# A change to a kernel

A Trainium2 kernel in Tile. Each change is traced through the code before it is run; then its result is given, and at the end why.

## The inputs

From the reference program:

~~~python
D_MODEL = 1024
BATCH = 1
SEQ = 1024
DEPTH = 1
DEC_BATCH = 1
DEC_SEQ = 32
PAST_LEN = 512
CHUNK = 64
WINDOW = 128
WIN_CHUNKS = WINDOW // CHUNK
HEAD_DIM = 64
N_HEADS = D_MODEL // HEAD_DIM
N_KV_HEADS = 4
GROUP = N_HEADS // N_KV_HEADS
Q_DIM = N_HEADS * HEAD_DIM
KV_DIM = N_KV_HEADS * HEAD_DIM
CONV_DIM = D_MODEL
CONV_WIDTH = 3
N_MEM = 256
MEM_HEADS = 4
MEM_HEAD_DIM = 64
MEM_DIM = MEM_HEADS * MEM_HEAD_DIM
D_FF = 4 * D_MODEL
EPS = 1e-6
ATTN_SCALE = HEAD_DIM ** -0.5
MEM_SCALE = MEM_HEAD_DIM ** -0.5
IN_COLS = Q_DIM + 2 * KV_DIM + 3 * CONV_DIM + 2 * D_MODEL
SPLITS = (Q_DIM, Q_DIM + KV_DIM, Q_DIM + 2 * KV_DIM, Q_DIM + 2 * KV_DIM + CONV_DIM,
          Q_DIM + 2 * KV_DIM + 2 * CONV_DIM, Q_DIM + 2 * KV_DIM + 3 * CONV_DIM,
          Q_DIM + 2 * KV_DIM + 3 * CONV_DIM + D_MODEL)
kernel_name = 'hybrid_chunk_stream_swa_sink_shortconv_step'
_drawn_inputs = setup_inputs
def setup_inputs(seed: int = 0) -> dict:
    key = jax.random.key(seed)
    ks = jax.random.split(key, 24)
    f32 = jnp.float32
    win_rows = min(WINDOW, PAST_LEN)
    def nrm(k, shape, scale):
        return jax.random.normal(k, shape, f32) * scale
    def gain(k, shape):
        return 1.0 + 0.05 * jax.random.normal(k, shape, f32)
    return {
        'x_prompt': nrm(ks[0], (BATCH, SEQ, D_MODEL), 1.0),
        'x_sample': nrm(ks[1], (DEC_BATCH, DEC_SEQ, D_MODEL), 1.0),
        'mem_prompt': nrm(ks[2], (BATCH, N_MEM, D_MODEL), 1.0),
        'cache_attn_k': nrm(ks[3], (DEPTH, DEC_BATCH, win_rows, N_KV_HEADS, HEAD_DIM), 1.0),
        'cache_attn_v': nrm(ks[4], (DEPTH, DEC_BATCH, win_rows, N_KV_HEADS, HEAD_DIM), 1.0),
        'state_conv': nrm(ks[5], (DEPTH, DEC_BATCH, CONV_WIDTH - 1, CONV_DIM), 1.0),
        'cache_mem_k': nrm(ks[6], (DEPTH, DEC_BATCH, N_MEM, MEM_HEADS, MEM_HEAD_DIM), 1.0),
        'cache_mem_v': nrm(ks[7], (DEPTH, DEC_BATCH, N_MEM, MEM_HEADS, MEM_HEAD_DIM), 1.0),
        'norm_mix_g': gain(ks[8], (DEPTH, D_MODEL)),
        'w_in': nrm(ks[9], (DEPTH, D_MODEL, IN_COLS), D_MODEL ** -0.5),
        'conv_w': nrm(ks[10], (DEPTH, CONV_WIDTH, CONV_DIM), CONV_WIDTH ** -0.5),
        'attn_sink': nrm(ks[11], (DEPTH, N_HEADS), 0.5),
        'w_attn_out': nrm(ks[12], (DEPTH, Q_DIM, D_MODEL), Q_DIM ** -0.5),
        'w_conv_out': nrm(ks[13], (DEPTH, CONV_DIM, D_MODEL), CONV_DIM ** -0.5),
        'w_mix_out': nrm(ks[14], (DEPTH, D_MODEL, D_MODEL), D_MODEL ** -0.5),
        'norm_cross_g': gain(ks[15], (DEPTH, D_MODEL)),
        'norm_mem_g': gain(ks[16], (DEPTH, D_MODEL)),
        'w_cq': nrm(ks[17], (DEPTH, D_MODEL, MEM_DIM), D_MODEL ** -0.5),
        'w_ckv': nrm(ks[18], (DEPTH, D_MODEL, 2 * MEM_DIM), D_MODEL ** -0.5),
        'w_co': nrm(ks[19], (DEPTH, MEM_DIM, D_MODEL), MEM_DIM ** -0.5),
        'norm_mlp_g': gain(ks[20], (DEPTH, D_MODEL)),
        'w_up': nrm(ks[21], (DEPTH, D_MODEL, D_FF), D_MODEL ** -0.5),
        'w_down': nrm(ks[22], (DEPTH, D_FF, D_MODEL), 0.5 * D_FF ** -0.5),
        'norm_final_g': gain(ks[23], (D_MODEL,)),
    }
def setup_inputs(seed=0):
    import zlib
    import numpy as np
    out = dict(_drawn_inputs(seed))
    spreads = {}
    factors = {'attn_sink': 6.201, 'norm_cross_g': 8.0}
    for name, (base, spread) in spreads.items():
        noise = np.random.default_rng([zlib.crc32(name.encode()), seed]).standard_normal(out[name].shape)
        drawn = base * np.exp(spread * noise) if base else spread * noise
        out[name] = __import__('jax').numpy.asarray(drawn.astype(out[name].dtype))
    for name, factor in factors.items():
        out[name] = (out[name] * factor).astype(out[name].dtype)
    return out
~~~

## The kernel

This version passes the check below. Parts that the changes do not touch are left out, as marked.

~~~python
from contextlib import ExitStack
import numpy as np
import concourse.bass as bass
import concourse.tile as tile
from concourse import mybir
from concourse._compat import with_exitstack
from concourse.masks import make_identity
F32 = mybir.dt.float32
F32R = mybir.dt.float32r
AF = mybir.ActivationFunctionType
ALU = mybir.AluOpType
AX = mybir.AxisListType
PSUM = bass.MemoryType.PSUM
DRAM = bass.MemoryType.DRAM
P = 128
D = 1024
NT = 1056
NPR = 1024
CH = [(0, 384), (384, 384), (768, 288)]
NF = 8
HT = 528
QT = 264
# ... lines 23 to 32 left out
def hybrid_step(ctx: ExitStack, tc: tile.TileContext, io):
    nc = tc.nc
    act, dve, pool_e, pe, sp = nc.scalar, nc.vector, nc.gpsimd, nc.tensor, nc.sync
    uid = [0]
    def nm(s):
        uid[0] += 1
        return f"{s}_{uid[0]}"
    def opened(name, **kw):
        cm = tc.tile_pool(name=name, **kw)
        return cm, cm.__enter__()
    def closed(cm):
        cm.__exit__(None, None, None)
    misc = ctx.enter_context(tc.tile_pool(name="misc", bufs=1))
    wp = ctx.enter_context(tc.tile_pool(name="wp", bufs=3))
    tp = ctx.enter_context(tc.tile_pool(name="tp", bufs=1))
    ps_cm, ps = opened("ps", bufs=1, space=PSUM)
    dram = ctx.enter_context(tc.tile_pool(name="dram", bufs=1, space=DRAM))
    ga_pool = ctx.enter_context(tc.tile_pool(name="ga", bufs=3))
    prm = misc.tile([P, NPARAM], F32, name="prm")
    ident = misc.tile([P, P], F32, name="ident")
    ones = misc.tile([P, 1], F32, name="ones")
    ones_r = misc.tile([P, P], F32R, name="ones_r")
    nsink = misc.tile([P, 20], F32, name="nsink")
    def col(j):
        return prm[:, j : j + 1]
    def spill(name):
# ... lines 59 to 65 stand in the diff
    UP = [(8 * g + i, 8 * g + i + 4) for g in range(4) for i in range(4)]
    usum_d = dram.tile([2, P, 2, 2, 512], F32, name="usum_d")
    gsum_d = dram.tile([7, P, 2, 2, 512], F32, name="gsum_d")
    a_d = spill("a_d")
    xs_d = {k: dram.tile([P, 4, 384], F32, name=f"xs_{k}") for k in ("n3", "b22", "n4")}
    mk_d = dram.tile([2, P, 256], F32, name="mk_d")
    mv_d = dram.tile([2, P, 256], F32, name="mv_d")
    def pin(ins):
        return tc.keep_in_program_order(ins)
# ... lines 75 to 77 left out
    def tmp(n, dt=F32):
        return tp.tile([P, n], dt, tag="ct", bufs=NCT, name=nm("ct"))
    def slot(pool, tag, n, dt=F32R, bufs=None):
        return pool.tile([P, n], dt, tag=tag, bufs=bufs, name=nm(tag))
    plan, worder, kept = [], [], {}
    def item(fn, *keys):
        plan.append((fn, keys))
        worder.extend(keys)
# ... lines 86 to 89 left out
    def split(hi, lo, src):
        act.copy(hi, src)
        dve.tensor_sub(lo, src, hi.bitcast(F32))
    def weight(key):
        name, *at = key
        if name in ("w_down", "w_sum"):
            q, j, t = at
            return (wsum_d if name == "w_sum" else io[name])[j, t, :, :, q].rearrange("i p c -> p i c")
        if name == "g_sum":
            return gsum_d[at[0]][:, at[1]].rearrange("p h c -> p (h c)")
        src = io[name]
        for j in at:
            src = src[j]
        return src
    fetched = []
    third = {}
    def fetch_w():
# ... lines 107 to 113 stand in the diff
        sp.dma_start(raw.rearrange("p (i c) -> p i c", i=4) if len(src.shape) == 3 else raw, src)
        fetched.append(raw)
    def issue_w():
        if not fetched:
            fetch_w()
        raw = fetched.pop(0)
        key = worder[wpos[0]]
        hi = wp.tile([P, 1024], F32R, tag="wh", name=nm("wh"))
        lo = wp.tile([P, 1024], F32R, tag="wl", name=nm("wl"))
        if kept.get(key) is not None:
            sp.dma_start(lo.bitcast(F32), kept[key])
            act.copy(hi, raw)
        else:
            split(hi, lo, raw)
            if key in kept:
                kept[key] = dram.tile([P, 1024], F32, name=nm("wl_d"))
# ... lines 130 to 132 left out
    def next_w(key):
        while len(ready) <= LOOK and wpos[0] < len(worder) and worder[wpos[0]] is not STOP:
            issue_w()
        k, w = ready.pop(0)
        assert k == key, (k, key)
        return w
    def run():
        for fn, keys in plan:
            fn(*[next_w(k) for k in keys])
        plan.clear()
    def gemm(out, w, acts):
        wh, wl = w
        for k, (hi, lo) in enumerate(acts):
            a = slice(k * P, k * P + P)
# ... lines 147 to 149 left out
    def gemm_tok(a, ws, acts, cols):
        for k in range(NF):
            wh, wl = ws[k // 4]
            s = slice((k % 4) * 256, (k % 4) * 256 + 256)
# ... lines 154 to 160 left out
    xacc = [None]
    def xacc_tile():
        xacc[0] = tp.tile([P, 1056], F32, tag="xacc", name=nm("xacc"))
        return xacc[0]
# ... lines 165 to 177 left out
    def stats_row(blocks, n, rcol):
        pr = ps.tile([P, n], F32, tag="pt", bufs=2, name=nm("pr"))
        dh, dl = tmp(n, F32R), tmp(n, F32R)
        for j, b in enumerate(blocks):
            s, r, eye = slice(j * P, b + P), rcol[:, j : j + 1], ident[:, j * P - b :]
            act.mul(dh[:, s], eye, r)
            dve.scalar_tensor_tensor(dl[:, s], eye, r, dh[:, s].bitcast(F32), op0=ALU.mult, op1=ALU.subtract)
# ... lines 185 to 187 left out
    def chunk_col(c):
        RC[c] = misc.tile([P, 3], F32, tag=f"rc{c}", name=nm("rc"))
        stats_col(accs[c], BLOCKS[c], RC[c])
    def chunk_row(c):
        n = CH[c][1]
        R[c] = misc.tile([P, n], F32, tag=f"R{c}", name=nm("R"))
        act.copy(R[c], stats_row(BLOCKS[c], n, RC[c]))
    def chunk_stats(c):
        chunk_col(c)
        chunk_row(c)
    def square_acc(x, f, c, on_pool=False):
        n = CH[c][1]
        if f == 0:
            accs[c] = [xacc[0][:, CH[c][0] : CH[c][0] + n]]
        acc = accs[c][0]
        sq = tmp(n) if f else acc
        if on_pool:
            pool_e.tensor_tensor(sq, x, x, op=ALU.mult)
        else:
            act.activation(sq, x, AF.Square)
        if f:
            pool_e.tensor_tensor(acc, acc, sq, op=ALU.add)
    def scaled_split(hi, lo, x, g, pinned=lambda x: x):
# ... lines 211 to 217 stand in the diff
    def raw_tile(dt=F32):
        return st.tile([P, NF * 384], dt, tag="raw", bufs=3, name=nm("raw"))
    xg = [[None] * NF for _ in CH]
    start_end = []
    def norm_x():
        pool_e.memset(ones, 1.0)
        act.copy(ones_r, ones.to_broadcast([P, P]))
# ... lines 225 to 228 left out
        def load_x():
            for c, (o, n) in enumerate(CH):
                raw = raw_tile()[:, : NF * n].rearrange("p (f t) -> p f t", f=NF)
                for h in range(4):
                    sp.dma_start(raw[:, 2 * h : 2 * h + 2], io[f"x{c}"][:, 2 * h : 2 * h + 2])
# ... lines 234 to 239 left out
                raws.append(raw)
# ... lines 241 to 244 left out
        def squares(c):
            n = CH[c][1]
            acc = st.tile([P, n], F32, tag="sum", bufs=2, name=nm("sum"))
            for f in range(NF):
                sq = st.tile([P, n], F32, tag="sq", bufs=2, name=nm("sq")) if f else acc
                (pin if c else lambda x: x)(act.activation(sq, raws[c][:, f], AF.Square))
# ... lines 251 to 263 left out
        kt = at_tile([P, NT], F32, "kt")
        ktt[0] = kt
        vs3 = {}
        def scaled(c):
            o, n = CH[c]
            chunk_row(c)
            k = kt[:, o : o + n]
            pool_e.tensor_tensor(k, k, R[c], op=ALU.mult)
            for j in range(3):
                v_scale(vs3[c, j], c, j)
        for c, (o, n) in enumerate(CH):
            a = acc_tile([P, n])
            gemm(a, wk, xg[c])
            act.copy(kt[:, o : o + n], a)
            if c < 2:
                parts(c + 1, range(NF), pin)
# ... lines 280 to 282 left out
            chunk_col(c)
# ... lines 284 to 343 left out
    def open_att():
        closed(st_cm)
        A["cm"], A["pool"] = opened("att", bufs=1, reuse_waits="tile", side="right")
        A["cvt"] = A["pool"].tile([P, NF, 4], F32, name="cvt")
    def at_tile(shape, dt, tag, bufs=1):
# ... lines 349 to 369 left out
        for at, e in extras:
# ... lines 371 to 410 left out
        hi = at_tile([P, NT], F32R, "KSh", 2)
        lo = at_tile([P, NT], F32R, "KSl", 2)
# ... lines 413 to 428 left out
    class Unit:
# ... lines 430 to 449 left out
            stl = at_tile([P, G, 257], F32, "S", 2)
# ... lines 451 to 483 left out
        def values(self):
# ... lines 485 to 490 left out
            c, at = (2, 256) if self.sample else (self.p // 3, (self.p % 3) * P)
# ... lines 492 to 547 left out
    def do_gate(to, extras=()):
# ... lines 549 to 569 left out
    PAIRS = range(1, NF)
    pieces = [("g", f, q) for f in PAIRS for q in range(2)]
    pieces += [(j, t, i) for j in range(4) for t in range(2) for i in range(4)]
    pieces += [("u", i, q) for i in range(2) for q in range(2)]
    def sum_tile(n):
        if n % 2:
            return xacc_tile()[:, :1024].rearrange("p (q c) -> p q c", q=4)
        return W["pool"].tile([P, 4, 256], F32, tag="ws", name=nm("ws"))
    def sum_step():
        old = W.pop("new", None)
        if pieces:
            at = pieces.pop(0)
            t = sum_tile(len(pieces))
            if at[0] in ("g", "u"):
                kind, f, q = at
# ... lines 585 to 591 left out
        if old:
            at, t = old
            for to, x, y in ((3, 2, 3), (2, 0, 2), (0, 0, 3), (1, 1, 0)):
                pin(pool_e.tensor_tensor(t[:, to], t[:, x], t[:, y], op=ALU.add))
            if at[0] in ("g", "u"):
                kind, f, q = at
# ... lines 598 to 609 left out
    for i, h in enumerate(hosts):
# ... lines 611 to 617 left out
        if i == 0:
            extras = [(0, pre.pop()), (2, units[0].turn)]
            first = units[0].values
# ... lines 621 to 634 left out
        item(lambda w, fn=fn, pre=pre: ([e() for e in pre], fn(w)), key)
    Y = {}
# ... lines 637 to 643 left out
        hi, lo = aop[c][k] = (yslot(c), yslot(c))
        pin(act.copy(hi, t))
        pin(dve.tensor_sub(lo, t, hi.bitcast(F32)))
    def open_top():
        Y["cm"], Y["top"] = opened("ytop", bufs=16, reuse_waits="tile", side="right")
    def open_y(*_):
        closed(A["cm"])
        closed(kv_cm)
        G["pool"] = ctx.enter_context(tc.tile_pool(name="gb", bufs=5, reuse_waits="tile", side="right"))
        for c in range(2):
            Y["cm", c], Y[c] = opened(f"ypool{c}", bufs=16, reuse_waits="tile", side="right")
# ... lines 655 to 657 left out
        for into, at, t, get in coming:
# ... lines 659 to 662 left out
        for into, at, src, cols, get in wanted[:n]:
# ... lines 664 to 683 left out
        for kind, c, f in (("b11", 0, k), ("b21", 0, k + 4), ("b12", 1, k), ("b22", 1, k + 4)):
# ... lines 685 to 687 left out
        for kind, c, f in (("b11", 0, k), ("b21", 0, k + 4), ("b12", 1, k), ("b22", 1, k + 4)):
# ... lines 689 to 692 left out
        hi, lo = gop[kind, k] = (slot(xpool, f"X{c}", 384), slot(xpool, f"X{c}", 384))
        pin(act.copy(hi, xq[kind]))
        pin(dve.tensor_sub(lo, xq[kind], hi.bitcast(F32)))
    def gx_sums(k):
        xq["n3"], xq["t2"] = (slot(G["pool"], f"Gb{c}", 384, F32) for c in range(2))
        pin(dve.tensor_sub(xq["n3"], xq["b12"], xq["b22"]))
        pin(dve.tensor_sub(xq["t2"], xq["b11"], xq["n3"]))
        xq["n1"], xq["n4"] = xq.pop("b12"), xq["b21"]
        pin(dve.tensor_sub(xq["n1"], xq["b11"], xq["n1"]))
        sp.dma_start(xs_d["n3"][:, k], xq["n3"])
        gx_split("b11", k, 0)
        gx_split("b21", k, 0)
    def gx_rest(k):
        pin(dve.tensor_sub(xq["n4"], xq["b21"], xq["t2"]))
        sp.dma_start(xs_d["n4"][:, k], xq["n4"])
        gx_split("t2", k, 1)
        gx_split("n1", k, 1)
    gx_steps = [lambda k=k, fn=fn: fn(k) for k in range(4) for fn in (gx_load, gx_norm, gx_sums, gx_rest)]
    def product(acc, w, half, acts, start):
        wh, wl = w
        for k, (hi, lo) in enumerate(acts):
            a = slice(512 * half + k * P, 512 * half + k * P + P)
# ... lines 715 to 717 left out
    def open_gates():
        closed(Y["cm"])
        Y["cm"], Y["top"] = opened("gtop", bufs=1, reuse_waits="tile", side="right")
        home = [lambda c=c: slot(G["pool"], f"Gb{c}", 384, F32) for c in range(2)]
        n4 = lambda: slot(Y["top"], "N4", 384, bufs=8)
        for kind, get in (("n3", lambda: yslot(1)), ("b22", lambda: yslot(1)), ("n4", n4)):
            wanted.extend((gop, (kind, k), xs_d[kind][:, k], home[k % 2], get) for k in range(4))
        wanted.extend((bcp[0], k, bc_d[0][:, k], 384, lambda: yslot(0)) for k in range(NF))
        pump(8)
    def close_gates():
        pump(0)
        assert not wanted
        closed(Y["cm"])
        closed(Y["cm", 1])
        open_top()
        Y["cm", 1], Y[1] = opened("ypool1", bufs=16, reuse_waits="tile", side="right")
# ... lines 734 to 748 left out
    def gate_pair(f):
        def take(key):
            k, w = ready.pop(0)
            assert k == key, (k, key)
# ... lines 753 to 759 left out
        la = {}
        def load_a(c):
            if (c, f) in sa:
                return
            la[c] = tmp(CH[c][1])
            sp.dma_start(la[c], a_d[c][:, f])
# ... lines 766 to 775 stand in the diff
        product(A, w1, 0, op("b11"), True)
        s1 = Y["top"].tile([P, 384], F32, tag="s1", name=nm("s1"))
        act.copy(s1, A)
        issue_w()
        if f < NF - 1:
            fetch_w()
        product(A, w1, 1, op("b21"), False)
        attended(0, into(tmp(384), A))
        pump(4 if f == 1 else 1)
        if (2, f) not in sa:
            a2 = gate_c2(w1)
            t = tmp(CH[2][1])
# ... lines 788 to 792 left out
        product(B, w4, 0, op("t2"), True)
        load_a(1)
        u2 = Y["top"].tile([P, 384], F32, tag="u2", name=nm("u2"))
# ... lines 796 to 799 left out
        product(C, w3, 1, op("n1"), True)
        v = Y["top"].tile([P, 384], F32, tag="v", name=nm("v"))
        dve.tensor_add(v, C, s1)
        product(B, w3, 0, op("n3"), False)
# ... lines 804 to 808 left out
        product(C, w4, 1, op("b22"), False)
        t = tmp(384)
# ... lines 811 to 815 left out
        product(B, w2, 1, op("n4"), False)
# ... lines 817 to 834 left out
    for f in range(NF):
# ... lines 836 to 838 left out
        else:
            extras += [(c, gx_steps.pop(0)) for c in range(3) if gx_steps]
        item(do_attn_out(f, extras), ("w_attn_out", f))
    assert not gx_steps
# ... lines 843 to 845 left out
        item(lambda f=f: gate_pair(f))
    item(close_gates)
    item(sum_step)
    m_cm = mpool = cr_cm = cr = None
    L, S = {}, {}
    def after_gates():
# ... lines 852 to 858 stand in the diff
    item(after_gates)
    mg = [[None] * NF for _ in CH]
    x1 = [[None] * NF for _ in CH]
    xc = [[None] * NF for _ in CH]
    def mslot(n):
        return mpool.tile([P, 384], F32R, tag="M", name=nm("M"))[:, :n]
    def gain_split(x, g, c):
        hi, lo = yslot(c), yslot(c)
        scaled_split(hi, lo, x, g)
        return hi, lo
    def do_conv_out(c, f):
        def fn(w):
            n = CH[c][1]
            t1 = tmp(n)
# ... lines 873 to 875 left out
            t = tmp(n)
            dve.tensor_mul(t, a, sg[c][f])
            (dve if f == NF - 1 else pool_e).tensor_tensor(t, t, t1, op=ALU.add)
# ... lines 879 to 881 left out
    def do_mix(c, f):
        def fn(w):
            n = CH[c][1]
            xt = tmp(n)
# ... lines 886 to 894 left out
    def mem_key(src, tag, bufs=1):
        t = cr.tile([P, 256], F32, tag="mkr", bufs=1, name=nm("mkr"))
        for e in range(2):
            sp.dma_start(t[64 * e : 64 * e + 64], src)
        hi = cr.tile([P, 256], F32R, tag=f"{tag}h", bufs=bufs, name=nm("mkh"))
        lo = cr.tile([P, 256], F32R, tag=f"{tag}l", bufs=bufs, name=nm("mkl"))
        split(hi, lo, t)
        return hi, lo
    def mem_val(src, tag):
        t = cr.tile([P, 256], F32, tag="mkr", bufs=1, name=nm("mvr"))
        sp.dma_start(t, src)
        v = cr.tile([P, 4, 2, 64], F32R, tag=tag, name=nm("mv"))
        s3 = t.rearrange("p (h d) -> p h d", h=4)
        act.copy(v[:, :, 0], s3)
# ... lines 909 to 916 left out
    qc, co = {}, [[None, None] for _ in CH]
    def do_cq(c, j):
        def fn(w):
# ... lines 920 to 922 left out
            t = tmp(n)
            dve.scalar_tensor_tensor(t, a, 0.125, R[c], op0=ALU.mult, op1=ALU.mult)
            for e in range(2):
                own, other = slice(64 * e, 64 * e + 64), slice(64 - 64 * e, 128 - 64 * e)
# ... lines 927 to 931 left out
    class Cross:
        def __init__(self, c, h):
            self.c, self.h, self.sample = c, h, h == 4
        def scores(self):
# ... lines 936 to 950 left out
            stl = cr.tile([P, G, 256], F32, tag="S", bufs=2, name=nm("S"))
            nmx, den, rec = (cr.tile([P, G], F32, tag=t, bufs=2, name=nm(t)) for t in ("nmx", "den", "rec"))
# ... lines 953 to 959 left out
        def turn(self):
            self.parts = []
            G = self.G
            for t in range(2):
# ... lines 964 to 967 left out
                ph = cr.tile([P, G, w], F32R, tag=f"PTh{t}", name=nm("PTh"))
                pl = cr.tile([P, G, w], F32R, tag=f"PTl{t}", name=nm("PTl"))
                split(ph, pl, pt[:, :, P - w :])
                self.parts.append((ph, pl))
        def values(self):
            c = self.c
            if co[c][0] is None:
                co[c] = [(yslot(c), yslot(c)) for _ in range(2)]
            vals = svals if self.sample else pvals
            o = ps.tile([P, P if self.sample else self.n], F32, tag="o", name=nm("o"))
            runs = [(h, slice(32 * h, 32 * h + 32)) for h in range(4)] if self.sample else [(self.h, slice(0, self.n))]
# ... lines 979 to 984 left out
            t = cr.tile([64, o.shape[-1]], F32, tag="tO", name=nm("tO"))
            act.copy(t, o[64:128])
            dve.tensor_add(t, o[0:64], t)
            for h, cols in runs:
                to = slice(256, 288) if self.sample else cols
                hi, lo = co[c][h // 2]
                rows = slice(64 * (h % 2), 64 * (h % 2) + 64)
                act.copy(hi[rows, to], t[:, cols])
                if h % 2 == 0:
                    dve.tensor_sub(lo[rows, to], t[:, cols], hi[rows, to].bitcast(F32))
                else:
                    h0 = cr.tile([64, cols.stop - cols.start], F32R, tag="h0", name=nm("h0"))
                    act.copy(h0, t[:, cols])
                    dve.tensor_sub(lo[rows, to], t[:, cols], h0.bitcast(F32))
    def do_co(c, half):
        def fn(w):
            n = CH[c][1]
            wh, wl = w
            fs = range(4 * half, 4 * half + 4)
            for f in fs:
                a = acc_tile([P, n])
                for k in range(2):
                    s = slice(((f % 4) * 2 + k) * P, ((f % 4) * 2 + k) * P + P)
                    hi, lo = co[c][k]
                    pe.matmul(a, wh[:, s], hi, start=(k == 0), stop=False)
                    pe.matmul(a, wh[:, s], lo, start=False, stop=False)
                    pe.matmul(a, wl[:, s], hi, start=False, stop=(k == 1))
                x = x1[c][f]
                dve.tensor_add(x, a, x)
                if c and f > 4:
                    sq = tmp(n)
                    act.activation(sq, x, AF.Square)
                    accs[c].append(sq)
                else:
                    square_acc(x, f, c)
# ... lines 1020 to 1031 stand in the diff
        closed(cr_cm)
        closed(Y["cm", 1])
        S["s"] = ctx.enter_context(tc.tile_pool(name="sums", bufs=8, reuse_waits="tile"))
# ... lines 1035 to 1047 stand in the diff
        nonlocal ps
        closed(Y["cm", 0])
        closed(ps_cm)
        S["b"] = ctx.enter_context(tc.tile_pool(name="b22", bufs=8, reuse_waits="tile", side="right"))
        L["cm2"], L["pool2"] = opened("late2", bufs=1, reuse_waits="tile", side="right")
        ps = ctx.enter_context(tc.tile_pool(name="ps2", bufs=1, space=PSUM, reuse_waits="tile"))
    def zslot(dt=F32R):
        return S["z"].tile([P, HT], dt, tag="Z", name=nm("Z"))
    def lslot(dt=F32):
        return S["l"].tile([P, HT], dt, tag="lt", name=nm("lt"))
    def lt():
# ... lines 1059 to 1081 stand in the diff
            act.copy(hi, t[:, :QT])
            pin(dve.tensor_sub(lo, t[:, :QT], hi.bitcast(F32)))
    def split_here(hi, lo):
        raw = lo.bitcast(F32)
        pin(act.copy(hi, raw))
        pin(dve.tensor_sub(lo, raw, hi.bitcast(F32)))
    def second_split(f):
        split_here(*xa[1][f])
# ... lines 1090 to 1092 left out
    def flush():
        for args in later:
            sp.dma_start(*args)
        later.clear()
    def up_one(i, q):
        def fn(w):
# ... lines 1099 to 1105 stand in the diff
            act.copy(s, a)
            put(quarter(s1_d[:, i], q), s)
            product(b, w, 1, xa[q][4:], True)
            dve.tensor_add(h, b, s)
            dve.scalar_tensor_tensor(h, h, 0.0, h, op0=ALU.max, op1=ALU.mult)
            put(quarter(op_d["b11"][:, i], q), h)
        return fn, ("w_up", UP[i][0])
    def up_two(i):
        held = []
        def first(w):
            flush()
            s = lslot()
            for q in range(2):
                a = acc_tile([P, QT])
                product(a, w, 0, xa[q][:4], True)
                act.copy(quarter(s, q), a)
# ... lines 1122 to 1124 left out
        def second():
            flush()
            w = held.pop()
            h = lslot()
            for q, a in enumerate(held):
                product(a, w, 1, xa[q][4:], False)
                act.activation(quarter(h, q), a, AF.Relu)
            act.activation(h, h, AF.Square)
            put(op_d["b11"][:, i], h)
        return [(first, ("w_up", UP[i][0])), (second,)]
    comb = {}
    def raw(kind, k):
        return comb[kind, k][1].bitcast(F32)
# ... lines 1138 to 1163 stand in the diff
    raws, wset = {}, {}
    def up_ready(i):
        raws[i] = [None, None]
        for w, tag in ((1, "s31"), (0, "s24")):
            t = L["pool"].tile([P, 1024], F32, tag=tag, name=nm(tag))
            sp.dma_start(t.rearrange("p (h c) -> p h c", h=2), usum_d[i][:, w])
            raws[i].append(t)
    def up_second(i):
        raws[i][1] = t = L["pool"].tile([P, 1024], F32, tag="wr2", bufs=2, name=nm("wr2"))
        sp.dma_start(t, io["w_up"][UP[i][1]])
    def up_fetch(i):
        r1 = wp.tile([P, 1024], F32, tag="wr", bufs=2, name=nm("wr"))
        r2 = L["pool"].tile([P, 1024], F32, tag="wr2", bufs=2, name=nm("wr2"))
# ... lines 1177 to 1179 left out
    def up_sums(i):
        r1, r2 = raws[i]
        a, b = slice(0, 512), slice(512, 1024)
        s31 = L["pool"].tile([P, 1024], F32, tag="s31", name=nm("s31"))
        s24 = L["pool"].tile([P, 1024], F32, tag="s24", name=nm("s24"))
        pool_e.tensor_tensor(s31[:, b], r2[:, a], r2[:, b], op=ALU.add)
        pool_e.tensor_tensor(s24[:, a], r1[:, a], s31[:, b], op=ALU.add)
        pool_e.tensor_tensor(s24[:, b], r1[:, b], s24[:, a], op=ALU.add)
        pool_e.tensor_tensor(s31[:, a], r1[:, a], r2[:, a], op=ALU.add)
        raws[i] += [s31, s24]
    def up_issue(i, which):
        if which == 3:
            hi, lo = (L["pool2"].tile([P, 1024], F32R, tag=t, name=nm(t)) for t in ("wh2", "wl2"))
        else:
            hi, lo = (wp.tile([P, 1024], F32R, tag=t, name=nm(t)) for t in ("wh", "wl"))
        split(hi, lo, raws[i][which - 1])
        wset[i, which] = (hi, lo)
    held, u2s = {}, {}
# ... lines 1198 to 1201 left out
    def doubled(banks, w, half, kind, start):
        for q, bank in enumerate(banks):
            product(bank, w, half, [tuple(quarter(x, q) for x in comb[kind, k]) for k in range(4)], start)
    def wide_tile():
        return ps.tile([P, 2, 512], F32, tag="acc2", bufs=3, name=nm("acc2"))
    def banks_of(t):
        return [t[:, q, :QT] for q in range(2)]
# ... lines 1209 to 1212 left out
    def up_t2(i):
        B[i] = wide_tile()
        doubled(banks_of(B[i]), wset[i, 4], 0, "t2", True)
        u = u2s[i] = lt()
        dve.tensor_sub(quarters(u), B[i][:, :, :QT], quarters(held[i][0]))
    def up_pair(i):
        last = i == len(UP) - 1
        s1, h11 = held[i]
        c = [ps.tile([P, 512], F32, tag="pt", bufs=2, name=nm("pc"))[:, :QT] for _ in range(2)]
        doubled(c, wset[i, 3], 1, "n1", True)
# ... lines 1223 to 1228 left out
        doubled(banks_of(B[i]), wset[i, 3], 0, "n3", False)
        h22 = lt()
        dve.tensor_sub(quarters(h22), B[i][:, :, :QT], quarters(s1))
# ... lines 1232 to 1234 left out
        put(op_d["b22"][:, i], h22)
        if i == 0:
            comb_split("b22")
# ... lines 1238 to 1248 left out
        doubled(c, wset[i, 4], 1, "b22", False)
        h12 = u2s.pop(i)
# ... lines 1251 to 1253 left out
        def sums():
            m3, m2 = lt(), lt()
            dve.tensor_sub(m3, h12, h22)
            put(op_d["n3"][:, i], m3)
            dve.tensor_sub(m2, h11, m3)
            put(op_d["t2"][:, i], m2)
            pool_e.tensor_tensor(h12, h11, h12, op=ALU.subtract)
            put(op_d["n1"][:, i], h12)
            return m2
        def more(m2):
# ... lines 1264 to 1271 stand in the diff
            pump2(4)
            issue_w()
        elif i == len(UP) - 2:
            wanted2.extend(("b11", k) for k in range(16))
            pump2(4)
        doubled(banks_of(B[i]), wset[i, 2], 1, "n4", False)
        h21 = s1
        dve.tensor_sub(quarters(h21), B[i][:, :, :QT], quarters(s1))
# ... lines 1280 to 1286 left out
    def worder_go():
        assert worder[wpos[0]] is STOP
# ... lines 1289 to 1291 left out
    KINDS = ["b11", "b21", "n4", "t2", "n3", "n1", "b22"]
    def dslots(kind, k):
        if KINDS.index(kind) % 2 == 0:
            tag = ("t2", "n1", "n3", "b22")[k // 4]
            pool = S["b" if tag == "b22" else "s"]
            return tuple(slot(pool, tag, HT) for _ in range(2))
        if k < 4:
            return tuple(slot(S["s"], "n4", HT) for _ in range(2))
        if k < 8:
            return tuple(zslot() for _ in range(2))
        if k < 11:
            return tuple(lslot(F32R) for _ in range(2))
        return tuple(slot(S["h"], "H", HT) for _ in range(2))
    def pump2(n):
        for hi, lo in coming2:
            split_here(hi, lo)
        coming2.clear()
        for kind, k in wanted2[:n]:
            hi, lo = dn[kind, k] = dslots(kind, k)
            sp.dma_start(lo.bitcast(F32), op_d[kind][:, k])
            coming2.append((hi, lo))
        del wanted2[:n]
    def open_down():
        flush()
        closed(L["cm"])
        closed(L["cm2"])
        S["h"] = ctx.enter_context(tc.tile_pool(name="hpool", bufs=10, reuse_waits="tile"))
    def cross_units(c):
        units = [Cross(c, h) for h in ([0, 1, 2, 3] if c < 2 else [4, 0, 1, 2, 3])]
        nu = len(units)
        for i in range(nu + 2):
            calls = []
            if i < nu:
                calls.append(units[i].scores)
            if 0 <= i - 2 < nu:
                calls.append(units[i - 2].values)
            if 0 <= i - 1 < nu:
                calls.append(units[i - 1].turn)
            yield ("call", calls)
    def cross_steps(c):
        steps = [("call", [mem_load if c == 0 else mem_load_s])]
        steps.append(("call", [lambda: chunk_stats(c)]))
        steps.append(("items", [(do_cq(c, j), ("w_cq", j)) for j in range(2)]))
        for i, step in enumerate(cross_units(c)):
            steps.append(step)
            if i < 4 - c:
                steps.append(("call", []))
        if c:
            steps.append(("call", []))
        steps.append(("items", [(do_co(c, 0), ("w_co", 0))]))
        steps.append(("items", [(do_co(c, 1), ("w_co", 1))]))
        if c == 0:
            steps.append(("call", [lambda: chunk_stats(c)]))
        return steps
    def beside(steps, fillers, late=()):
        for i, filler in enumerate(fillers):
            item(*filler)
            for x in [x for at, x in late if at == i]:
                item(lambda x=x: x())
            if steps:
                kind, what = steps.pop(0)
                for x in what:
                    if kind == "items":
# ... lines 1355 to 1361 left out
        ]
    for name, n in (("w_conv_out", NF), ("w_mix", NF), ("w_cq", 2), ("w_co", 2)):
        kept.update(((name, j), None) for j in range(1, n, 2))
    trunks = [trunk(c) for c in range(3)]
    trunks[0].insert(NF, trunks[1].pop(0))
    left = beside([], trunks[0], [(i, lambda: pump(2)) for i in range(NF)])
# ... lines 1368 to 1374 stand in the diff
    for i in range(3):
        fillers += [ones_q[i]] + mixes[2 * i + 2 : 2 * i + 4]
    opened_at = len(fillers) - 1
    fillers += ones_q[3:]
    for i in range(NQ, len(UP)):
        fillers += up_two(i)
    at = {}
    def then(i, *what):
        at.setdefault(i, []).extend(what)
    call = lambda fn, *args: lambda: item(lambda: fn(*args))
    assert len(left) == 1
    then(0, *[call(x) for x in left[0][1]], call(mem_load_s))
    then(1, call(chunk_stats, 1))
    then(2, *[lambda j=j: item(do_cq(1, j), ("w_cq", j)) for j in range(2)])
    for f in range(NF):
        then(2 + f, call(normed, 0, f))
    for i, (_, calls) in zip((3, 5, 7, 9, 11, 12), cross_units(1)):
        then(i, *[call(x) for x in calls])
    then(14, lambda: item(do_co(1, 0), ("w_co", 0)))
    then(15, lambda: item(do_co(1, 1), ("w_co", 1)))
    then(16, call(chunk_col, 1))
    then(17, call(chunk_row, 1))
    assert opened_at == 18
# ... lines 1398 to 1423 stand in the diff
        for x in at.get(i, []):
            x()
    worder.append(STOP)
    def up_start():
        open_second()
        up_load(0)
        up_issue(0, 4)
        second_b22()
        up_issue(0, 3)
# ... lines 1433 to 1439 stand in the diff
    item(open_down)
    SEGS = [
        [(0, slice(0, 264), 0, slice(0, 264)), (0, slice(264, 384), 1, slice(0, 120)), (1, slice(0, 144), 1, slice(120, 264))],
        [(1, slice(144, 384), 0, slice(0, 240)), (2, slice(0, 24), 0, slice(240, 264)), (2, slice(24, 288), 1, slice(0, 264))],
    ]
    done, ended = [0] * 3, {}
    def squares_of(c, x):
        if c == 2 and done[c] == NF - 1:
            sq = tmp(CH[c][1])
# ... lines 1449 to 1453 left out
    def to_x1(h, f, banks, add=True, last=False):
        for c, at, q, frm in SEGS[h]:
            if banks[q] is None:
                continue
            x, a = x1[c][f][:, at], banks[q][:, frm]
# ... lines 1459 to 1464 left out
    def part(banks, w, kind, t):
        wh, wl = w
        for q, a in enumerate(banks):
            if a is None:
                continue
            for k in range(8):
                hi, lo = (quarter(x, q) for x in dn[kind, 8 * t + k])
                s = slice(k * P, k * P + P)
# ... lines 1473 to 1478 left out
    def prod(kind, j, t, then, q=None):
        def fn(w):
            if t == 0:
                bank[j] = banks_for(q)
            part(bank[j], w, kind, t)
            if t == 1:
                for h, f, add, last in then:
                    to_x1(h, f + j, bank[j], add, last)
        return fn
    def final(c):
        chunk_stats(c)
        for f in range(NF):
            y = tmp(CH[c][1])
# ... lines 1492 to 1496 left out
    def final_last(c):
        turned = [wide_tile() for _ in range(3)]
# ... lines 1499 to 1506 left out
        chunk_col(c)
# ... lines 1508 to 1524 left out
    def stage(kind, w, then, q=None, each=None, more=None):
# ... lines 1526 to 1571 left out
def _biases():
# ... lines 1573 to 1582 left out
    new = np.where(np.arange(128) >= 96, np.arange(128) - 96, 0)
# ... lines 1584 to 1654 left out
~~~

## The check

Each version is built for the chip and then run in the instruction-level simulator with its race detector on. The run must end, and the outputs must be finite and agree with the reference within bounds. A version can fail by a data race, a semaphore race, a deadlock, NaN or inf, wrong values, a read of memory that it has not written, or a refusal by the build. The simulator fills memory that was never written with NaN and refuses most reads of bytes that still belong to an earlier tile. Tile gives a tile its slot at its first write; tiles of one tag take their slots in the order in which the code first writes them, while other ready work may be reordered; a deadlock over slots is found when the kernel is built.

## Change 1, to the kernel above

~~~diff
--- before.py
+++ after.py
@@ -59,7 +59,7 @@
         return [dram.tile([P, NF, n], F32, name=f"{name}{c}") for c, (_, n) in enumerate(CH)]
     ao_d = [[dram.tile([P, 2, n], F32, name=f"ao_d{c}_{kv}") for kv in range(KV)] for c, (_, n) in enumerate(CH)]
     bc_d, m1_d = spill("bc_d"), spill("m1_d")
-    xn_d = [dram.tile([P, NF, HT], F32, name=f"xn_d{h}") for h in range(2)]
+    xn_d = dram.tile([P, NF, NT], F32, name="xn_d")
     op_d = {k: dram.tile([P, 16, HT], F32, name=f"{k}_d") for k in ("b11", "b21", "b22", "n1", "n3", "t2", "n4")}
     s1_d = dram.tile([P, 16, HT], F32, name="s1_d")
     wsum_d = dram.tile([4, 2, 4, P, 4, 256], F32, name="wsum_d")
@@ -107,7 +107,7 @@
         if third:
             third["n"] += 1
         if third and third["n"] % 3 == 0:
-            raw = third["pool"].tile([P, 1024], F32, tag="wr3", name=nm("wr3"))
+            raw = W["pool"].tile([P, 4, 256], F32, tag="ws", name=nm("wr3")).rearrange("p q c -> p (q c)")
         else:
             raw = wp.tile([P, 1024], F32, tag="wr", bufs=2, name=nm("wr"))
         src = weight(worder[wpos[0] + len(fetched)])
@@ -211,7 +211,7 @@
         pinned(act.mul(hi, x, col(g)))
         pinned(dve.scalar_tensor_tensor(lo, x, col(g), hi.bitcast(F32), op0=ALU.mult, op1=ALU.subtract))
     W = {}
-    W["cm"], W["pool"] = opened("wsum", bufs=1, reuse_waits="tile")
+    W["pool"] = ctx.enter_context(tc.tile_pool(name="wsum", bufs=1, reuse_waits="tile"))
     x_cm, xpool = opened("xpool", bufs=16)
     kv_cm, kvp = opened("kv", bufs=1)
     st_cm, st = opened("start", bufs=1, side="right")
@@ -766,10 +766,9 @@
         op = lambda kind: [gop[kind, k] for k in range(4)]
         w1 = take(("w_in", 34 + f))
         if f == 1:
-            third.update(n=2, pool=Y["top"])
+            assert not pieces and "new" not in W
+            third["n"] = 2
             fetch_w()
-        if f == NF - 1:
-            third.clear()
         load_a(0)
         load_a(2)
         A, B, C = (acc_tile([P, 384]) for _ in range(3))
@@ -852,7 +851,6 @@
         nonlocal m_cm, mpool, cr_cm, cr
         assert not pieces and "new" not in W
         closed(x_cm)
-        closed(W["cm"])
         xacc_tile()
         m_cm, mpool = opened("mpool", bufs=18, reuse_waits="tile")
         cr_cm, cr = opened("cross", bufs=1, reuse_waits="tile", side="right")
@@ -1020,12 +1018,12 @@
         return fn
     def open_first():
         closed(m_cm)
-        S["l"] = ctx.enter_context(tc.tile_pool(name="first", bufs=6, reuse_waits="tile"))
+        S["l"] = ctx.enter_context(tc.tile_pool(name="first", bufs=4, reuse_waits="tile"))
         S["z"] = ctx.enter_context(tc.tile_pool(name="second", bufs=8, reuse_waits="tile"))
         for f in range(NF):
             z = zslot()
             xa[1][f] = (quarter(z, 0), quarter(z, 1))
-            sp.dma_start(xa[1][f][1].bitcast(F32)[:, : CH[0][1] - QT], xn_d[0][:, f, QT : CH[0][1]])
+            sp.dma_start(xa[1][f][1].bitcast(F32)[:, : CH[0][1] - QT], xn_d[:, f, QT : CH[0][1]])
         for name in ("w_cq", "w_co"):
             del kept[name, 1]
     def open_sums():
@@ -1035,13 +1033,13 @@
         for kind in ("t2", "n1", "n3", "n4"):
             for k in range(4):
                 comb[kind, k] = tuple(slot(S["s"], kind, HT) for _ in range(2))
-        n = CH[1][0] + CH[1][1] - HT
         for k in range(4):
-            sp.dma_start(raw("t2", k), xn_d[0][:, k])
-            sp.dma_start(raw("n1", k)[:, :n], xn_d[1][:, k, :n])
-            sp.dma_start(raw("n3", k)[:, :n], xn_d[1][:, k + 4, :n])
-            sp.dma_start(raw("n4", k), xn_d[0][:, k + 4])
+            sp.dma_start(raw("t2", k), xn_d[:, k, :HT])
+            sp.dma_start(raw("n1", k)[:, :HA], xn_d[:, k, HT : HT + HA])
+            sp.dma_start(raw("n3", k)[:, :HA], xn_d[:, k + 4, HT : HT + HA])
+            sp.dma_start(raw("n4", k), xn_d[:, k + 4, :HT])
     def open_late():
+        third.clear()
         closed(Y["cm"])
         L["cm"], L["pool"] = opened("late", bufs=1, reuse_waits="tile")
     def open_second():
@@ -1059,23 +1057,19 @@
         return zslot(F32)
     quarter = lambda t, q: t[:, QT * q : QT * q + QT]
     quarters = lambda t: t.rearrange("p (q t) -> p q t", q=2)
-    def in_halves(c):
-        o, n = CH[c]
-        for h in range(2):
-            a, b = max(o, HT * h), min(o + n, HT * h + HT)
-            if a < b:
-                yield h, slice(a - HT * h, b - HT * h), slice(a - o, b - o)
+    HA = CH[2][0] - HT
+    top = {}
     xa = [[None] * NF for _ in range(2)]
     def normed(c, f):
         t = tmp(CH[c][1])
         pin(dve.scalar_tensor_tensor(t, x1[c][f], col(G_MLP + f), R[c], op0=ALU.mult, op1=ALU.mult))
-        for h, to, at in in_halves(c):
-            if c < 2 or f > 3:
-                sp.dma_start(xn_d[h][:, f, to], t[:, at])
+        o, n = CH[c]
+        if c < 2 or f > 3:
+            sp.dma_start(xn_d[:, f, o : o + n], t)
         if c == 1:
             sp.dma_start(xa[1][f][1].bitcast(F32)[:, CH[0][1] - QT :], t[:, : HT - CH[1][0]])
         if c == 2:
-            sp.dma_start(raw("n1" if f < 4 else "n3", f % 4)[:, HT - CH[c][1] :], t)
+            top[f] = t
         if c == 0:
             hi, lo = (yslot(0)[:, :QT] for _ in range(2))
             xa[0][f] = (hi, lo)
@@ -1099,7 +1093,7 @@
             flush()
             a, b = (acc_tile([P, QT]) for _ in range(2))
             if q == 0 and i < 3:
-                s, h = (cr.tile([P, QT], F32, tag=t, bufs=2, name=nm(t)) for t in ("us", "uh"))
+                s, h = (cr.tile([P, QT], F32, tag=t, name=nm(t)) for t in ("us", "uh"))
             else:
                 s, h = lslot()[:, :QT], lslot()[:, :QT]
             product(a, w, 0, xa[q][:4], True)
@@ -1138,26 +1132,43 @@
     def second_b22():
         for k in range(4):
             comb["b22", k] = tuple(slot(S["b"], "b22", HT) for _ in range(2))
-            sp.dma_start(raw("b22", k), xn_d[1][:, k + 4])
-    t2s = {}
+            sp.dma_start(raw("b22", k), xn_d[:, k + 4, HT:])
+    def comb_part(kind, k, at, x):
+        hi, lo = comb[kind, k]
+        pin(act.copy(hi[:, at], x))
+        return lambda: pin(dve.tensor_sub(lo[:, at], x, hi[:, at].bitcast(F32)))
+    def sums_early(k):
+        at = slice(0, HA)
+        n3, t2, n1, n4 = (tmp(HA) for _ in range(4))
+        pin(dve.tensor_sub(n3, raw("n1", k)[:, at], raw("n3", k)[:, at]))
+        pin(dve.tensor_sub(t2, raw("t2", k)[:, at], n3))
+        pin(dve.tensor_sub(n1, raw("t2", k)[:, at], raw("n1", k)[:, at]))
+        pin(dve.tensor_sub(n4, raw("n4", k)[:, at], t2))
+        for low in [comb_part(kind, k, at, x) for kind, x in (("n3", n3), ("t2", t2), ("n1", n1), ("n4", n4))]:
+            low()
+    late = {}
+    LATE = slice(HA, HT)
+    def late_tiles():
+        n = HT - HA
+        x = xacc_tile()
+        tiles = [x[:, i * n : i * n + n] for i in range(3)]
+        tiles += [L["pool"].tile([P, n], F32, tag=f"late{i}", name=nm("late")) for i in range(3)]
+        late.update(((kind, k), tiles.pop(0)) for k in range(3) for kind in ("n3", "t2"))
     def sums_first(k):
-        if k == 1:
-            n3, n1 = (L["pool"].tile([P, 1024], F32, tag=t, name=nm(t))[:, :HT] for t in ("s31", "s24"))
-        else:
-            n3, n1 = xacc[0][:, :HT], xacc[0][:, HT:]
-        t2 = t2s[k] = L["pool"].tile([P, 1024], F32, tag="wr2", bufs=2, name=nm("t2"))[:, :HT]
-        pin(dve.tensor_sub(n3, raw("n1", k), raw("n3", k)))
-        sp.dma_start(raw("n3", k), n3)
-        pin(dve.tensor_sub(t2, raw("t2", k), n3))
-        pin(dve.tensor_sub(n1, raw("t2", k), raw("n1", k)))
-        sp.dma_start(raw("n1", k), n1)
-        pin(act.copy(comb["t2", k][0], t2))
+        if k == 3:
+            late.update(((kind, k), tmp(HT - HA)) for kind in ("n3", "t2"))
+        n3, t2 = late["n3", k], late["t2", k]
+        b12, b22 = top.pop(k), top.pop(k + 4)
+        pin(dve.tensor_sub(n3, b12, b22))
+        pin(dve.tensor_sub(t2, raw("t2", k)[:, LATE], n3))
+        pin(dve.tensor_sub(b12, raw("t2", k)[:, LATE], b12))
+        for low in [comb_part("t2", k, LATE, t2), comb_part("n1", k, LATE, b12)]:
+            low()
     def sums_then(k):
-        t2 = t2s.pop(k)
-        hi, lo = comb["t2", k]
-        pin(dve.tensor_sub(lo, t2, hi.bitcast(F32)))
-        pin(pool_e.tensor_tensor(t2, raw("n4", k), t2, op=ALU.subtract))
-        sp.dma_start(raw("n4", k), t2)
+        n3, t2 = late["n3", k], late["t2", k]
+        pin(dve.tensor_sub(t2, raw("n4", k)[:, LATE], t2))
+        for low in [comb_part("n3", k, LATE, n3), comb_part("n4", k, LATE, t2)]:
+            low()
     def comb_split(kind):
         for k in range(4):
             split_here(*comb[kind, k])
@@ -1264,8 +1275,6 @@
             m4 = h11
             pool_e.tensor_tensor(m4, h21, m2, op=ALU.subtract)
             put(op_d["n4"][:, i], m4)
-        if i == 0:
-            comb_split("n4")
         if not last:
             m2 = sums()
         if last:
@@ -1368,7 +1377,7 @@
     item(lambda: pump(0))
     left = beside(cross_steps(0), trunks[1])
     normeds = lambda c, at: [(at + f, lambda f=f: normed(c, f)) for f in range(NF)]
-    NQ = 6
+    NQ = 7
     ones_q = [up_one(i, q) for q in range(2) for i in range(NQ)]
     mixes = trunks[2][NF:]
     fillers = trunks[2][:NF] + mixes[:2]
@@ -1398,26 +1407,26 @@
     then(18, call(open_first))
     for f in range(NF):
         then(19 + f // 4, call(normed, 1, f))
-        then(21, call(second_split, f))
+        then(22, call(second_split, f))
     then(19, call(chunk_col, 2))
     then(20, call(chunk_row, 2))
     then(21, lambda: item(do_cq(2, 0), ("w_cq", 0)))
     then(22, lambda: item(do_cq(2, 1), ("w_cq", 1)))
-    for i, (_, calls) in zip((23, 24, 26, 27, 29, 30, 31), cross_units(2)):
+    for i, (_, calls) in zip((23, 25, 26, 28, 29, 31, 32), cross_units(2)):
         then(i, *[call(x) for x in calls])
-    then(32, call(open_sums))
-    then(33, lambda: item(do_co(2, 0), ("w_co", 0)))
-    then(34, lambda: item(do_co(2, 1), ("w_co", 1)))
-    then(35, call(open_late), call(chunk_col, 2))
-    then(36, call(chunk_row, 2))
-    then(37, call(xacc_tile))
-    for f in (0, 4, 1, 5, 2, 6, 3, 7):
-        then(37, call(normed, 2, f))
+    then(33, call(open_sums))
+    then(34, lambda: item(do_co(2, 0), ("w_co", 0)))
+    then(35, lambda: item(do_co(2, 1), ("w_co", 1)))
     for k in range(4):
-        then(39 + k, call(sums_first, k), *([call(sums_then, k - 1)] if k else []))
+        then(34 + k, call(sums_early, k))
+    then(36, call(open_late), call(chunk_col, 2))
+    then(37, call(chunk_row, 2))
+    then(38, call(late_tiles))
+    for k in range(4):
+        then(38 + k, call(normed, 2, k), call(normed, 2, k + 4), call(sums_first, k))
+        then(43 + k, call(sums_then, k))
     then(41, call(up_ready, 0))
-    then(43, call(sums_then, 3), call(up_second, 0))
-    then(44, call(comb_split, "n1"))
+    then(43, call(up_second, 0))
     assert len(fillers) == 48
     for i, filler in enumerate(fillers):
         item(*filler)
@@ -1433,7 +1442,6 @@
         up_ready(1)
         up_second(1)
         up_t2(0)
-        comb_split("n3")
     item(up_start)
     for i in range(len(UP)):
         item(lambda i=i: up_pair(i))
~~~

### Trace

1. The hunks in order:
- `xn_d` goes from two [P,8,528] DRAM tiles to one [P,8,1056].
- The third weight buffer in `fetch_w` moves to tag "ws" of `W["pool"]`.
- `W["pool"]` stays open to the end instead of closing in `after_gates`.
- `gate_pair` sets `third["n"] = 2` at f == 1 behind an assertion. The clear moves to `open_late`.
- `open_first` gives pool "first" `bufs=4` instead of 6.
- `open_first` and `open_sums` index the new `xn_d`.
- `normed` keeps chunk 2 in `top[f]` instead of sending it into `raw("n1")` or `raw("n3")`.
- `up_one` uses one buffer each for "us" and "uh".
- `sums_early`, `late_tiles` and new forms of `sums_first` and `sums_then` replace the full-width sums. The calls `comb_split("n1")`, `comb_split("n3")` and `comb_split("n4")` go.
- `NQ` goes from 6 to 7, and the schedule shifts.

2. `xn_d` ranges. `HA = 768 - 528 = 240` and `HT - HA = 288`, which is chunk 2's width. Does any read meet an unwritten column? Chunk 2 is stored only for f > 3, so `xn_d[:, 0:4, 768:1056]` is never written. `open_sums` reads k at 0:528 and 528:768, and k+4 at the same ranges, all from chunks 0 and 1. `second_b22` reads k+4 at 528:1056, and `if c < 2 or f > 3` stored those. `open_first` reads 264:384, which chunk 0 stored at fillers 2 to 9. Closed: every range has an earlier writer.

3. Schedule indices. Fillers 0 to 9 are `trunks[2][:NF] + mixes[:2]`. Fillers 10 to 18 are three groups of one `up_one` and two mixes, so `opened_at` is 18. `ones_q[3:]` has 11 items, at 19 to 29. `up_two` for i = 7..15 gives 18 items, at 30 to 47, for a total of 48. The first q == 1 item is `ones_q[7]`, at filler 23. `second_split` runs after filler 22, so before it. The assertions on 18 and 48 hold.

4. "us" and "uh" with one buffer. At i = 0 (filler 10) `put` queues the stores. At i = 1 (filler 13) `flush()` issues them before the new tile is written. The new tile then waits for a DMA already in the program. No cycle.

5. `third` and "ws". The tag has one slot. Every third fetch takes it, and `issue_w` pops and splits that raw before a fetch three later. `.rearrange("p q c -> p (q c)")` gives [P,1024], which suits the same destinations. The assertion `not pieces and "new" not in W` at f == 1 depends on how many `sum_step` calls the hosts make. Those lines are left out, so it stays open.

6. Late sums. Does `top` hold too many "ct" slots? Each k allocates `normed(2,k)` and `normed(2,k+4)`, and `sums_first(k)` pops both, so two are live at a time. k == 3 adds two that last to `sums_then(3)` at 46. `late_tiles` cuts three 288-column views from `xacc` (864 of 1056) and three tiles from `late`, which covers k = 0..2 for n3 and t2. The `xacc` content of chunk 2's squares was consumed by `chunk_col` at 36, before 38. In `comb_part`, hi and lo are written only in the range `at`. For n1, sources are read at `[:, :HA]` by all four subs before the first overwrite of lo, because the four subtractions precede the `comb_part` list. In the list, all four hi copies come before the lows. For t2 the late half `raw("t2", k)[:, LATE]` is read for t2 and for b12 before its low is written. `raw("n4")[:, LATE]` is read in `sums_then` before its low. n1's hi and lo late halves come from b12. All halves of n3, t2, n1 and n4 are covered, so the removed `comb_split` calls are replaced.

7. Pool "first" with four slots. In the printed lines `lslot` has the users `up_one`, `up_two` and `dslots`. `up_one` from i = 3 takes two tiles, and `flush()` at the next item issues the earlier pair's stores, so two old and two new make four. `up_two` takes one per half. These fit.

8. `dslots` is unchanged: `if k < 11: return tuple(lslot(F32R) for _ in range(2))` after `if k < 8`. It applies to kinds of odd index, namely b21, t2 and n1. For those, k = 8, 9, 10 take 2 + 2 + 2 = 6 "lt" tiles. The neighbours are sized to the tile: n4 has k 0..3, 8 of 8; "Z" has k 4..7, 8 of `bufs=8`; "H" has k 11..15, 10 of `bufs=10`. Pool "first" used to be 6 of 6 and is now 6 against 4. k = 8 takes slots 0 and 1, k = 9 slots 2 and 3, and k = 10 must wait for k = 8's pair to be released.

9. Can k = 8's pair be released before k = 10 is needed? `part` runs, for each bank q, `for k in range(8)` over `dn[kind, 8 * t + k]`, so t = 1 reads k = 8, 9, 10, ..., 15. `prod` repeats this for each j with its own weights. The first trip reads k = 8 (slots 0, 1), k = 9 (slots 2, 3), then k = 10. Where both banks are present, k = 8 is read again for q = 1 after k = 10 for q = 0; in any case it is read again for a later j. The release of k = 8 depends on all its readers. The TensorE skill page states that MATMULs keep program order, so where the queue follows the written order the later read of k = 8 stands behind the matmul on k = 10.

10. The cycle: the DMA `sp.dma_start(lo.bitcast(F32), op_d[kind][:, k])` for k = 10 waits for k = 8's slot. That slot waits for the last matmul on k = 8. That matmul likely waits for the matmul on k = 10, which waits for that DMA. Could `S["l"]` be another, larger pool by then? The printed lines set it only in `open_first`, and `open_down` opens only "hpool". Nothing printed closes the cycle.

11. Space. "first" gives up 2 x 528 x 4 = 4224 bytes, "ws" keeps 4096 longer, and `late` gains 3 x 288 x 4 = 3456. The whole total cannot be formed from the printed pools, so a refusal for space stays only possible.

12. Weighing. The DRAM ranges, the split halves and the schedule close. The certain fault on every schedule is six simultaneously live "lt" tiles per odd kind in four slots. The assertion of step 5 and the space of step 11 could stop the build earlier, but neither follows from a printed line. The forecast is a slot deadlock in the down projection, found at build.

Verdict before the run: it deadlocks (chance of passing: 4 in 100).

### Result

The version deadlocked.

~~~text
DeadlockException: Deadlock detected!
Tile n4_3150_18313 (needed by I-18314, InstDMACopy from kernel.py::1320) is waiting for a slot of tag 'n4' of pool 'sums' (bufs=8); all of that tag's slots are held by n4_3024_17200, n4_3025_17201, n4_3026_17203, n4_3027_17204, n4_3028_17206, n4_3029_17207, n4_3034_17270, n4_3035_17271.
Tile Z_3161_18388 (needed by I-18389, InstDMACopy from kernel.py::1320) is waiting for a slot of tag 'Z' of pool 'second' (bufs=8); all of that tag's slots are held by Z_3036_17273, Z_3037_17274, Z_3038_17276, Z_3039_17277, Z_3045_17361, Z_3046_17362, Z_3047_17364, Z_3048_17365.
Tile lt_3054_17442 (needed by I-17506, InstTensorCopy from kernel.py::1080) is waiting for a slot of tag 'lt' of pool 'first' (bufs=4); all of that tag's slots are held by lt_3049_17367, lt_3050_17368, lt_3055_17443, lt_3057_17446.
Tile wh_3122_18003 (needed by I-18005, InstTensorCopy from kernel.py::91) is waiting for a slot of tag 'wh' of pool 'wp' (bufs=3); all of that tag's slots are held by wh_3080_17655, wh_3093_17785, wh_3112_17928.
Tile wr_3137_18140 (needed by I-18141, InstDMACopy from kernel.py::114) is waiting for a slot of tag 'wr' of pool 'wp' (bufs=2); all of that tag's slots are held by wr_3121_18001, wr_3131_18071.
If the tiles on a line above must be live at the same time, raise bufs= for their tag or give some of them another tag.
  line 1645, in kernel: with tile.TileContext(nc, schedule_with_timeline_sim=True) as tc:
~~~

## Trying a fix

Steps 8 to 10 found it. `lt_3049` and `lt_3050` are the pair of k = 8, `lt_3055` and `lt_3057` the low tiles of k = 9 and 10; `lt_3054` finds no fifth slot in `bufs=4`. `H` can take k = 10, keeping the smaller "first".

~~~diff
--- before.py
+++ after.py
@@ -1309,5 +1309,5 @@
         if k < 8:
             return tuple(zslot() for _ in range(2))
-        if k < 11:
+        if k < 10:
             return tuple(lslot(F32R) for _ in range(2))
         return tuple(slot(S["h"], "H", HT) for _ in range(2))
@@ -1325,5 +1325,5 @@
         closed(L["cm"])
         closed(L["cm2"])
-        S["h"] = ctx.enter_context(tc.tile_pool(name="hpool", bufs=10, reuse_waits="tile"))
+        S["h"] = ctx.enter_context(tc.tile_pool(name="hpool", bufs=12, reuse_waits="tile"))
     def cross_units(c):
         units = [Cross(c, h) for h in ([0, 1, 2, 3] if c < 2 else [4, 0, 1, 2, 3])]
~~~

Odd kinds then take four `lt` tiles for k = 8 and 9 and twelve `H` tiles for k = 10 to 15, both exact. `hpool` grows to 25344 bytes per partition; the closed pools `late` and `late2` held at least 19840 + 8192 = 28032, so space should do. The left-out pump order should reach k = 10 after `open_down`. A numeric fault in the late sums, hidden so far, is the remaining risk; their arithmetic agrees on paper. Chance of passing: 83 in 100.

The patched version passed the check.

The run confirms the cure: ten slots of `H` became twelve, no check was loosened, and the pass also clears the late sums and the space. The patched version was not run on a chip. `bufs=4` in "first" is kept; 4224 bytes more go to `hpool`. The k values given for `lt_3049` to `lt_3057`, like the forecast's pump order, rest on left-out calls. Restoring `bufs=6` is another place, with its space untested.

## Why change 1 failed

A tag needs a slot for every tile that is live at once, and Tile gives the slot at the first write. In `pump2` the lo tile is written by DMA and the hi tile only at the next call, in `split_here`, so the later pair's lo can take a slot before an earlier hi. Before the change, `bufs=6` matched the six tiles of k = 8, 9 and 10 exactly.

On a chip. The build stops while the instructions are being ordered, so no program exists and nothing reaches a chip.

The trace in hindsight. Steps 8 and 9 decided it: six live "lt" tiles against four slots.

Step 8, "k = 9 slots 2 and 3", step 9, "k = 9 (slots 2, 3)", and step 10, "the DMA `sp.dma_start(lo.bitcast(F32), op_d[kind][:, k])` for k = 10 waits", are false: k = 10's lo likely has its slot, and what waits is the copy into k = 9's hi.

Step 7, "`up_one` from i = 3 takes two tiles", is true but incomplete: q == 1 with i = 0 to 2 takes two as well. Step 6, "by all four subs", is false: `raw("n1")` is read by two.

The patched version settles step 5's assertion and step 11's space. Step 4 rested on `put`, which is left out.

To carry over. When a change shrinks a pool's `bufs`, recount the live tiles of every later user of its tag, here `dslots` and not only `up_one` and `up_two`, and place them by first write rather than by the `tile()` call.
